# A change to a kernel

A Trainium2 kernel in raw Bass. Each change is traced through the code before it is run; then its result is given, and at the end why.

## The inputs

From the reference program:

~~~python
D_MODEL = 1024
BATCH = 1
SEQ = 512
DEPTH = 2
CHUNK = 64
N_A = max(1, DEPTH // 2)
N_B = DEPTH - N_A
GDN_HEADS = 8
GDN_HEAD_DIM = 128
GDN_WIDTH = GDN_HEADS * GDN_HEAD_DIM
CONV_WIDTH = 4
SB_HEADS = 16
SB_HEAD_DIM = 64
SB_WIDTH = SB_HEADS * SB_HEAD_DIM
Q_BLOCK = 128
EPS = 1e-6
DEPTH_2 = 1
HEAD_DIM = 64
MIX_WIDTH = D_MODEL
FOURIER_WIDTH = MIX_WIDTH // 2
ATTN_WIDTH = MIX_WIDTH - FOURIER_WIDTH
N_FOURIER_GROUPS = FOURIER_WIDTH // HEAD_DIM
N_SLOTS = ATTN_WIDTH // HEAD_DIM
DILATED_CONFIGS = ((128, 1), (512, 4), (2048, 16))
N_CFG = len(DILATED_CONFIGS)
N_ATTN_HEADS = N_SLOTS * N_CFG
QKV_WIDTH = N_ATTN_HEADS * HEAD_DIM
IN_WIDTH = 2 * FOURIER_WIDTH + 3 * QKV_WIDTH + ATTN_WIDTH
SPLIT_POINTS = tuple(int(p) for p in np.cumsum([FOURIER_WIDTH, FOURIER_WIDTH, QKV_WIDTH, QKV_WIDTH, QKV_WIDTH]))
NORM_EPS = 1e-6
MASK_VALUE = -1e30
_drawn_inputs = setup_inputs
def setup_inputs(seed=0):
    out = dict(first_inputs(seed))
    for name, value in second_inputs(seed + 1).items():
        if name != "x":
            out[name + "_2"] = value
    return out
def setup_inputs(seed=0):
    import zlib
    import numpy as np
    out = dict(_drawn_inputs(seed))
    spreads = {}
    factors = {'norm_g': 7.386,
     'b_ada': 2.792,
     'o_gain_a': 8.0,
     'kv_norm_g': 8.0,
     'b_ada_kv': 8.0,
     'k_gain': 8.0,
     'q_gain_b': 8.0,
     'norm_w_2': 6.51,
     'q_norm_w_2': 8.0,
     'k_norm_w_2': 8.0}
    for name, (base, spread) in spreads.items():
        noise = np.random.default_rng([zlib.crc32(name.encode()), seed]).standard_normal(out[name].shape)
        drawn = base * np.exp(spread * noise) if base else spread * noise
        out[name] = __import__('jax').numpy.asarray(drawn.astype(out[name].dtype))
    for name, factor in factors.items():
        out[name] = (out[name] * factor).astype(out[name].dtype)
    return out
~~~

## The kernel

This version passes the check below. Parts that the changes do not touch are left out, as marked.

~~~python
from contextlib import ExitStack
import numpy as np
import concourse.bass as bass
from concourse import mybir
F32 = mybir.dt.float32
F32R = mybir.dt.float32r
BF16 = mybir.dt.bfloat16
I32 = mybir.dt.int32
ALU = mybir.AluOpType
ACT = mybir.ActivationFunctionType
LN_EXP = "natural_log_exp_and_others"
T, D = 512, 1024
KD = D // 128
NT = T // 128
HG, CH = 8, 64
HB = 16
HS, NCLS = 8, 4
EPS = 1e-6
BIG = 1e30
LEVELS = [2, 4, 8, 16, 32]
_C = {}
_at = 0
for _name, _n in (("ident", 128), ("ones", 128), ("onesbd", 128), ("tri", 128), ("half0", 128), ("half1", 128),
                  ("decmask", 128), ("m1t", 128), ("lev", 64 * len(LEVELS)), ("negtri", 128), ("negones", 128), ("strict", 128),
                  ("band", 128), ("eps", 1), ("first32", 1)):
    _C[_name] = (_at, _at + _n)
    _at += _n
N_CST = _at
def constants():
# ... lines 30 to 33 left out
    def put(name, v):
        cst[:, _C[name][0]:_C[name][1]] = v
# ... lines 36 to 38 left out
    put("tri", same & (p <= c))
    put("half0", np.broadcast_to(p < CH, (128, 128)))
    put("half1", np.broadcast_to(p >= CH, (128, 128)))
    put("decmask", np.where(same & (p <= c), 0.0, -BIG))
    put("m1t", (p // 2 == c // 2) & (p < c))
# ... lines 44 to 51 left out
    put("eps", EPS)
    put("first32", p % 32 == 0)
    def dft(n):
        angle = 2 * np.pi * (np.outer(np.arange(n), np.arange(n)) % n) / n
        return np.cos(angle) / np.sqrt(n), np.sin(angle) / np.sqrt(n)
    cs, ss = dft(T)
    dft_t = np.stack([cs, ss], 1).astype(np.float32)
# ... lines 59 to 70 left out
    bias = np.stack([np.where(d[:, None, :] >= 0, -slopes[None, :, None] * d[:, None, :], -BIG)
                     for d in (dist_a, dist_b)])
    return {"cst": cst, "dft_t": dft_t, "dft_d": dft_d, "pick": pick.reshape(8, 512),
            "bias": bias.astype(np.float32)}
def mixer_stack(nc, x, c, norm_g, w_ada, b_ada, w_in_a, conv_w_a, a_log_a, dt_bias_a, o_gain_a, w_out_a,
                kv_norm_g, w_ada_kv, b_ada_kv, w_kv, k_gain, w_in_b, q_gain_b, w_out_b, norm_w_2, w_in_2,
                q_norm_w_2, k_norm_w_2, w_fourier_2, w_out_2, cst, dft_t, dft_d, pick, bias, out):
    ctx = ExitStack()
    with ctx:
        def sb(name, shape, dt=F32, scope=None):
            return (scope or ctx).enter_context(nc.sbuf_tensor(name, shape, dt))
        def sem(name):
            return ctx.enter_context(nc.semaphore(name))
        xT = sb("xT", [128, KD, T])
        raw = sb("raw", [128, 2, 2048])
        cs = sb("cs", [128, N_CST])
        cols1 = sb("cols1", [128, 104])
        cols2 = sb("cols2", [128, 122])
        mods = sb("mods", [128, 64])
        amul = sb("amul", [128, 3, KD])
        cact = sb("cact", [128, KD])
        arow = sb("arow", [128, 256])
        qcol = sb("qcol", [128, 16])
        gt = sb("gt", [128, 16, 32])
        bandbf = sb("bandbf", [128, 2, 128], BF16)
        nmx = sb("nmx", [128, 2, 4, HS])
        sme = sb("sme", [128, 2, 4, HS])
        def C(name):
            return cs[:, _C[name][0]:_C[name][1]]
        ident, ones, onesbd, tri = C("ident"), C("ones"), C("onesbd"), C("tri")
        epsc = C("eps")
        with ExitStack() as scope:
            whi = sb("whi", [128, 2, 2048], F32R, scope)
            wlo = sb("wlo", [128, 2, 2048], F32R, scope)
            with ExitStack() as s2:
                work4 = sb("work4", [128, 4, 512], F32, s2)
                tmpu = sb("tmpu", [128, 2, 512], F32, s2)
                rbuf = sb("rbuf", [128, 2, 512], F32, s2)
            with ExitStack() as s2:
                att = sb("att", [128, 3, 1280], F32, s2)
            with ExitStack() as s2:
                sc2 = sb("sc2", [128, 2, 512], F32, s2)
                p2 = sb("p2", [128, 2, 512], F32, s2)
# ... lines 114 to 128 left out
        hold = sb("hold", [128, 12288])
        assert hold is not None
        with ExitStack() as A:
            with ExitStack() as s2:
# ... lines 133 to 136 left out
            with ExitStack() as s2:
                XT = sb("XT", [128, HG, NT, 128], F32, s2)
# ... lines 139 to 155 left out
            V = sb("V", [128, NT, HG, 128], F32, A)
# ... lines 157 to 184 left out
                gf = sb("gf", [128, 4, T], F32, s2)
                pf = sb("pf", [128, NT, 2, 512], F32, s2)
                dfts = sb("dfts", [128, NT, 2, 512], F32, s2)
                wfs = sb("wfs", [64, 8, 64], F32, s2)
                dds = sb("dds", [64, 2, 128], F32, s2)
                wbd = sb("wbd", [128, 4, 2, 128], F32, s2)
            qB = sb("qB", [128, 8, T], F32, Cc)
            with ExitStack() as s2:
                st8 = sb("st8", [8, 8, T], F32, s2)
            kB = sb("kB", [128, 8, T], F32, Cc)
            with ExitStack() as s2:
                kA = sb("kA", [128, 4, T], F32, s2)
                vA = sb("vA", [128, 5, 512], F32, s2)
            with ExitStack() as s2:
                vB = sb("vB", [128, NCLS, 2, 512], F32, s2)
                picks = sb("picks", [8, 4, 128], F32, s2)
            pad_c = sb("pad_c", [128, 18 * 256], F32, Cc)
            biast = sb("biast", [128, 2, 2, 256], F32, Cc)
            vst = sb("vst", [128, 2, 512], F32, Cc)
        ps = ctx.enter_context(nc.psum_tensor("ps", [128, 8, 512], F32))
        dense = [ps[:, b, :] for b in range(4)]
        modps, modrow = ps[:, 7, 0:64], ps[:, 7, 128:384]
        baps = ps[:, 6, :]
        w2q, w2k, w2v = 1024, 2560, 4096
        blocks = ([(w_in_a[0], 512 * i, "ch") for i in range(6)] + [(w_in_a[0], 3072 + 512 * i, "t") for i in range(2)]
                  + [(w_out_a[0], 512 * i, "ch") for i in range(2)]
                  + [(w_kv, 512 * i, "ch") for i in range(2)] + [(w_kv, 1024 + 512 * i, "t") for i in range(2)]
                  + [(w_in_b[0], 512 * i, "ch") for i in range(4)] + [(w_out_b[0], 512 * i, "ch") for i in range(2)]
                  + [(w_in_2, 0, "ch"), (w_in_2, 512, "ch"), (w_in_2, 5632, "ch"),
                     (w_in_2, w2q, "ch"), (w_in_2, w2k, "ch"), (w_in_2, w2v, "t"),
                     (w_in_2, w2q + 512, "ch"), (w_in_2, w2q + 1024, "ch"),
                     (w_in_2, w2k + 512, "ch"), (w_in_2, w2k + 1024, "ch"),
                     (w_in_2, w2v + 512, "t"), (w_in_2, w2v + 1024, "t")]
                  + [(w_out_2, 512 * i, "t") for i in range(2)])
        (D_QKV, D_Z, D_OUTA, D_KB, D_VB, D_QB, D_ZB, D_OUTB, D_U, D_GF, D_GA, D_QA2, D_KA2, D_VA2, D_QB2, D_KB2, D_VB2,
         D_OUT2) = (0, 6, 8, 10, 12, 14, 16, 18, 20, 21, 22, 23, 24, 25, 26, 28, 30, 32)
        ada = ([(w_ada[0], 512 * i) for i in range(6)] + [(w_ada[1], 512 * i) for i in range(6)]
               + [(w_ada_kv, 512 * i) for i in range(4)])
        EARLY = 4
        order = ([("dense", d) for d in range(D_OUTA)]
                 + [("ada", a) for a in range(EARLY, 16)] + [("dense", d) for d in range(D_OUTA, len(blocks))])
        load_of = {what: r for r, what in enumerate(order)}
        def raw_ch(s):
            return raw[:, s, :].rearrange("p (k n) -> p k n", k=KD)
        def early(u):
            return (ada_a if u < 4 else ada_b)[:, u % 4, :].rearrange("p (k n) -> p k n", k=KD)
        halves = [sum(kind == "t" for _, _, kind in blocks[:d]) for d in range(len(blocks))]
        def unit_used(eng, d, s):
            if blocks[d][2] == "ch":
                eng.wait_ge(dense_full, 4 * d + 2 * s + 2)
            elif s == 0:
                eng.wait_ge(half_done, halves[d] + 1)
            else:
                eng.wait_ge(dense_full, 4 * d + 4)
        def unit(buf, s, kind):
            return buf[:, s, :].rearrange("p (k n) -> p k n", k=KD if kind == "ch" else KD // 2)
        SQ_A, SQ_GDN, SQ_B, SQ_KB, SQ_QB, SQ_C, SQ_QA2, SQ_KA2, SQ_QB2, SQ_KB2 = 0, 8, 24, 32, 40, 48, 56, 60, 64, 72
        G_A, G_GDN, G_B, G_KB, G_QB, G_C, G_QA2, G_KA2, G_QB2, G_KB2 = 0, 1, 17, 18, 26, 34, 35, 39, 43, 51
        def ssbank(g):
            return ps[:, 4 + g % 2, :]
        (cst_loaded, rows_loaded, x_loaded, small_loaded, cols_full, cols_ready, cact_ready, xt_full, xt_ready,
         ada_done, mods_ready, sq_ready, sq_used, ss_read, r_ready, u_ready, hhi_ready, hlo_ready, wba_split,
         ba_full) = (sem(n) for n in (
             "cst_loaded", "rows_loaded", "x_loaded", "small_loaded", "cols_full", "cols_ready", "cact_ready",
             "xt_full", "xt_ready", "ada_done", "mods_ready", "sq_ready", "sq_used", "ss_read", "r_ready", "u_ready",
             "hhi_ready", "hlo_ready", "wba_split", "ba_full"))
        ada_loaded = [sem(f"ada_loaded{u}") for u in range(2 * EARLY)]
        raw_loaded = [sem(f"raw_loaded{s}") for s in range(2)]
        hi_ready, lo_ready, half_done, dense_full = (sem(n) for n in ("hi_ready", "lo_ready", "half_done", "dense_full"))
# ... lines 254 to 271 left out
        (fc_loaded, wf_full, wbd_done, pf_full, pf_done, f_full, yf_done, va_zero, sco_full,
         sco_done, exp_done, pt_full, pt_done, wv_full, n_done, st_full, st_done, mixw_act, mixw_dve, pk_full, mixp_done,
         mixhi_done, mixlo_done, out2_done, stored) = (sem(n) for n in (
             "fc_loaded", "wf_full", "wbd_done", "pf_full", "pf_done", "f_full", "yf_done", "va_zero", "sco_full", "sco_done", "exp_done", "pt_full", "pt_done", "wv_full", "n_done", "st_full",
             "st_done", "mixw_act", "mixw_dve", "pk_full", "mixp_done", "mixhi_done", "mixlo_done", "out2_done", "stored"))
        bf_ready, mixt_done, row_done, mod_full = (sem(n) for n in ("bf_ready", "mixt_done", "row_done", "mod_full"))
        bat_done = sem("bat_done")
        v_moved = [sem(f"v_moved{s}") for s in range(2)]
# ... lines 280 to 283 left out
        def even(ap, b):
            return ap.rearrange("p i (n two b) -> p i n two b", two=2, b=b)[:, :, :, 0, :]
        def odd(ap, b):
            return ap.rearrange("p i (n two b) -> p i n two b", two=2, b=b)[:, :, :, 1, :]
        @block.sync
        def _(sp):
            def raw_free(r, s):
                what, n = order[r - 1]
                sp.wait_ge(ada_done if what == "ada" else lo_ready, 2 * n + s + 1)
            def load(r):
                what, n = order[r]
                for s in range(2):
                    if r:
                        raw_free(r, s)
                    if what == "dense" and blocks[n][2] == "t":
                        w, col, _ = blocks[n]
                        src = w[512 * s:512 * s + 512, col:col + 512].rearrange("(k p) n -> p k n", p=128)
                        dst = unit(raw, s, "t")
                    else:
                        w, col = ada[n] if what == "ada" else blocks[n][:2]
                        src = w[:, col + 256 * s:col + 256 * s + 256].rearrange("(k p) n -> p k n", p=128)
                        dst = raw_ch(s)
                    sp.dma_start(dst, src).then_inc(raw_loaded[s], 16)
            sp.dma_start(xnat[:, :, :], x[0].rearrange("(i p) n -> p i n", p=128)).then_inc(x_loaded, 16)
            for u in range(2 * EARLY):
                sp.dma_start(early(u), w_ada[0][:, 256 * u:256 * u + 256].rearrange("(k p) n -> p k n", p=128)
                             ).then_inc(ada_loaded[u], 16)
            load(0)
            with sp.Fori(1, 6) as i:
                for s in range(2):
                    sp.wait_ge(lo_ready, i * 2 + (s - 1))
                    src = w_in_a[0][:, bass.ds(i * 512 + 256 * s, 256)].rearrange("(k p) n -> p k n", p=128)
                    sp.dma_start(raw_ch(s), src).then_inc(raw_loaded[s], 16)
            for r in range(load_of["dense", 6], len(order)):
                load(r)
            for b in range(2):
                for t in range(NT):
                    sp.wait_ge(out2_done, 4 * b + t + 1)
                    sp.dma_start(out[0, 128 * t:128 * t + 128, 512 * b:512 * b + 512],
                                 qB[:, 4 * b + t, :]).then_inc(stored, 16)
            sp.wait_ge(stored, 16 * 2 * NT)
        @block.gpsimd
        def _(pool):
            def split_lo(d, s):
                pool.wait_ge(hi_ready, 2 * d + s + 1)
                pool.tensor_tensor(wlo[:, s, :], raw[:, s, :], whi[:, s, :].bitcast(F32),
                                   ALU.subtract).then_inc(lo_ready, 1)
# ... lines 331 to 337 left out
            for d in (D_Z, D_Z + 1):
                for s in range(2):
                    split_lo(d, s)
            identb = ident.unsqueeze(1).broadcast_to([128, 4, 128])
            def restore(p, lv, s):
                pool.tensor_copy(yib[:, s, lv % 2, :, :], identb).then_inc(yi_init, 1)
# ... lines 344 to 362 left out
            for t in range(NT):
                z = zs[:, t, :].rearrange("p (h n) -> p h n", h=HG)
                pool.tensor_tensor(z, z, ogain[:, :].unsqueeze(1).broadcast_to([128, HG, 128]),
                                   ALU.mult).then_inc(gz_done, 1)
            pool.wait_ge(gate_act, 9)
            for j in range(1, 2 * NT - 1):
                for g in range(2):
                    hs = slice(4 * g, 4 * g + 4)
                    pool.wait_ge(s_done, 2 * (j - 1) + g + 1)
                    decay = gt[:, 12 + j % 2, 8 * (j // 2) + 4 * g:8 * (j // 2) + 4 * g + 4]
                    pool.tensor_tensor(Sgl[:, hs, :], Sst[:, hs, :], decay.unsqueeze(2).broadcast_to([128, 4, 128]),
                                       ALU.mult).then_inc(sg_done, 1)
            for d in range(D_OUTA, D_OUTB):
# ... lines 376 to 387 left out
        def _(act):
            A = nc.scalar.activation
            def rowdma(dst, src):
                act.dma_start(dst, src).then_inc(rows_loaded, 16)
            def as_rows(v, k):
                return v.rearrange("(r p) -> r p", r=k)
            act.dma_start(cs[:, :], cst).then_inc(cst_loaded, 16)
            rowdma(rows[0:8, 0, :], as_rows(c[0], 8))
# ... lines 396 to 411 left out
            def split_hi(d, s):
                act.wait_ge(raw_loaded[s], 16 * (load_of["dense", d] + 1))
                if d:
                    unit_used(act, d - 1, s)
                A(whi[:, s, :], raw[:, s, :], ACT.Copy).then_inc(hi_ready, 1)
            def square(n, src):
                if n >= 4:
                    act.wait_ge(sq_used, n - 3)
                A(work4[:, n % 4, :], src, ACT.Square).then_inc(sq_ready, 1)
# ... lines 421 to 433 left out
            def root(g, summed, width):
                act.wait_ge(sq_used, summed)
                if g >= 2:
                    r_used(g - 2)
                A(rbuf[:, g % 2, :], ssbank(g), ACT.Ln, scale=1.0 / width, bias=epsc).then_inc(ss_read, 1)
                act.wait_ge(ss_read, g + 1)
                A(rbuf[:, g % 2, :], rbuf[:, g % 2, :], ACT.Exp, scale=-0.5).then_inc(r_ready, 1)
            def norm_hi(n, dst, shift):
                act.wait_ge(u_ready, n + 1)
                if shift is None:
                    A(dst, tmpu[:, n % 2, :], ACT.Copy).then_inc(hhi_ready, 1)
                else:
                    A(dst, tmpu[:, n % 2, :], ACT.Identity, bias=shift).then_inc(hhi_ready, 1)
            act.wait_ge(cols_ready, 1)
            A(cact[:, :], cols1[:, 0:8], ACT.Silu).then_inc(cact_ready, 1)
            nc.scalar.preload_act_table_set(LN_EXP)
            for k in range(KD):
# ... lines 451 to 462 left out
            def qkv_block(i):
                for s in range(2):
                    act.wait_ge(raw_loaded[s], (i + (load_of["dense", 0] + 2)) * 16)
                    act.wait_ge(dense_full, i * 4 + (2 * s + 2))
                    A(whi[:, s, :], raw[:, s, :], ACT.Copy).then_inc(hi_ready, 1)
                    for j in (2 * s, 2 * s + 1):
                        act.wait_ge(conv_done, i * 4 + (j + 1))
                        A(qkvT[:, bass.ds(i * 4 + j, 1), :].rearrange("p a n -> p (a n)"), work4[:, j, :],
                          ACT.Silu).then_inc(silu_done, 1)
# ... lines 472 to 475 left out
            def qk_norms(t0):
                for t in range(t0, t0 + 4):
                    square(SQ_GDN + t, qkvT[:, t, :])
                for t in range(t0, t0 + 4):
                    root(G_GDN + t, SQ_GDN + t + 1, 1)
            def z_silu(b):
                for t in range(NT):
                    act.wait_ge(dense_full, 4 * (D_Z + b) + t + 1)
                    A(zs[:, t, 512 * b:512 * b + 512], dense[t], ACT.Silu).then_inc(zs_done, 1)
# ... lines 485 to 556 left out
            def y_hi(i):
                for g in range(2):
                    n = 2 * i + g
                    act.wait_ge(y_tp, n + 1)
                    A(yA_hi[:, 4 * g:4 * g + 4, 128 * i:128 * i + 128],
                      ps[:, 6 + g, :].rearrange("p (h n) -> p h n", h=4), ACT.Copy).then_inc(yhi_done, 1)
# ... lines 563 to 571 left out
            def next_hi(d, s):
                if d + 1 < len(blocks):
                    split_hi(d + 1, s)
            def out_squares(d, base, n):
                for s in range(2):
                    next_hi(d, s)
                    for j in (2 * s, 2 * s + 1):
                        act.wait_ge(res_done, n + j + 1)
                        square(base + (n + j) % 8, xT[:, (n + j) % 8, :])
# ... lines 581 to 588 left out
            def row_squares(d, sq, src, n):
                for s in range(2):
                    next_hi(d, s)
                    for j in (2 * s, 2 * s + 1):
                        act.wait_ge(kq_done, n + j + 1)
                        square(sq + j, src(j))
            def roots(g, sq):
                for j in range(4):
                    root(g + j, sq + j + 1, 64)
            def copies(d, dst, done, func):
                for s in range(2):
                    next_hi(d, s)
                for j in range(4):
                    act.wait_ge(dense_full, 4 * d + j + 1)
                    A(dst(j), dense[j], func).then_inc(done, 1)
# ... lines 604 to 636 left out
            def head_logs(n):
                a = att[:, n % 3, :]
                act.wait_ge(qk_full, n + 1)
                if n >= 3:
                    act.wait_ge(pv_full, n - 2)
                A(a, logits(n % 2), ACT.Abs).then_inc(abs_done, 1)
                act.wait_ge(abs_done, n + 1)
                A(a, a, ACT.Exp, scale=-1.0).then_inc(e_done, 1)
                act.wait_ge(e_done, n + 1)
                A(a, a, ACT.Ln, bias=1.0).then_inc(l_done, 1)
            def head_weights(n):
                act.wait_ge(sfx_full, n + 1)
                A(att[:, n % 3, :], logits(n % 2), ACT.Exp).then_inc(wt_done, 1)
            def logits(s):
                return ps[:, 3 * s:3 * s + 3, :].rearrange("p b n -> p (b n)")[:, 0:1280]
            def yb_hi(kt):
                act.wait_ge(yb_done, kt + 1)
                A(yB_hi[:, kt, :], ybt[:, kt % 2, :], ACT.Copy).then_inc(ybhi_done, 1)
# ... lines 655 to 679 left out
            def v_tile(n, d, t, moves):
                act.wait_ge(dense_full, 4 * d + t + 1)
                if n >= 2:
                    act.wait_ge(v_moved[n % 2], v_count[n])
                A(vst[:, n % 2, :], dense[t], ACT.Copy).then_inc(v_done, 1)
                act.wait_ge(v_done, 8 + n + 1)
                for dst, src in moves(t, vst[:, n % 2, :]):
                    act.dma_start(dst, src).then_inc(v_moved[n % 2], 16)
            def moves_a(t, src):
                return [(vA[64:128, t, :], src[0:64, :]), (vA[0:64, t + 1, :], src[64:128, :])]
            def moves_b(cfg):
                return lambda t, src: [(vB[32 * t:32 * t + 32, r, cfg, :], src[r:128:4, :]) for r in range(NCLS)]
# ... lines 692 to 706 left out
            def bias_load(grp, hp):
                if hp >= 2:
                    act.wait_ge(sco_done, 32 * grp + 8 * (hp - 1))
                act.dma_start(biast[:, hp % 2, :, :], bias[grp, :, 2 * hp:2 * hp + 2, :]).then_inc(bias_loaded[hp % 2], 16)
# ... lines 711 to 728 left out
            def keep_sum(grp, hp, keep):
                act.wait_ge(wv_full, 16 * grp + 4 * hp + 4)
                A(keep[:, hp, :], ps[:, 6 + hp % 2, :], ACT.Copy).then_inc(n_done, 1)
# ... lines 732 to 777 left out
                act.wait_ge(mixp_done, hp + 1)
                A(mix_hi[:, 4 + hp, :], yst[:, hp % 2, :], ACT.Copy).then_inc(mixhi_done, 1)
            next_hi(D_OUT2, 0)
            next_hi(D_OUT2, 1)
        @block.vector
        def _(dve):
            STT, TT, copy = dve.scalar_tensor_tensor, dve.tensor_tensor, dve.tensor_copy
            dve.wait_ge(cst_loaded, 16)
            copy(bandbf[:, 0, :], ident)
            copy(bandbf[:, 1, :], C("band")).then_inc(bf_ready, 1)
            dve.wait_ge(cols_full, 1)
            copy(cols1[:, :], ps[:, 4, 0:104]).then_inc(cols_ready, 1)
            dve.wait_ge(cols_full, 2)
            copy(cols2[:, :], ps[:, 5, 0:122]).then_inc(cols_ready, 1)
            dve.wait_ge(cols_ready, 2)
            dve.tensor_scalar(qcol[:, 0:1], cols2[:, 121:122], 64.0 ** -0.5, None, ALU.mult).then_inc(bf_ready, 1)
            dve.tensor_scalar(qcol[:, 1:13], cols2[:, 96:108], 64.0 ** -0.5, None, ALU.mult).then_inc(bf_ready, 1)
            dve.wait_ge(wba_split, 1)
            TT(wba_lo[:, :, :], wba[:, :, :], wba_hi[:, :, :].bitcast(F32), ALU.subtract).then_inc(wba_split, 1)
            def ada_row(u):
                dve.wait_ge(ada_done, u + 1)
                copy(arow[:, :], modrow).then_inc(row_done, 1)
            for u in range(8):
                ada_row(u)
            dve.wait_ge(mod_full, 8)
            TT(mods[:, 0:16], modps[:, 0:16], cols1[:, 24:40], ALU.add).then_inc(mods_ready, 1)
            dve.wait_ge(mods_ready, 1)
            STT(amul[:, 0, :], mods[:, 8:16], 1.0, cols1[:, 8:16], ALU.add, ALU.mult).then_inc(mods_ready, 1)
            def norm(n0, g, mul, shift, hi, lo):
                dve.wait_ge(r_ready, g + 1)
                def low(k):
                    dve.wait_ge(hhi_ready, n0 + k + 1)
                    dve.wait_ge(u_ready, n0 + k + 1)
                    if shift is None:
                        TT(lo[:, k, :], tmpu[:, k % 2, :], hi[:, k, :].bitcast(F32), ALU.subtract).then_inc(hlo_ready, 1)
                    else:
                        STT(lo[:, k, :], tmpu[:, k % 2, :], mods[:, shift + k:shift + k + 1],
                            hi[:, k, :].bitcast(F32), ALU.add, ALU.subtract).then_inc(hlo_ready, 1)
                for k in range(KD):
                    if n0 + k >= 2:
                        dve.wait_ge(hlo_ready, n0 + k - 1)
                    STT(tmpu[:, k % 2, :], xT[:, k, :], mul[:, k:k + 1], rbuf[:, g % 2, :],
                        ALU.mult, ALU.mult).then_inc(u_ready, 1)
# ... lines 821 to 825 left out
            def conv_tile(i, j):
                y, src = work4[:, j, :], dense[j]
                def tap(n):
                    return cols2[:, bass.ds(i * 4 + (24 * n + j), 1)]
                dve.wait_ge(dense_full, i * 4 + (j + 1))
                dve.tensor_scalar(y, src, tap(3), None, ALU.mult).then_inc(conv_step, 1)
                for n in (1, 2):
                    dve.wait_ge(conv_step, i * 12 + (3 * j + n))
                    STT(y[:, n:], src[:, 0:T - n], tap(3 - n), y[:, n:], ALU.mult, ALU.add).then_inc(conv_step, 1)
                dve.wait_ge(conv_step, i * 12 + (3 * j + 3))
                STT(y[:, 3:], src[:, 0:T - 3], tap(0), y[:, 3:], ALU.mult, ALU.add).then_inc(conv_done, 1)
# ... lines 837 to 843 left out
            dve.wait_ge(ba_full, 1)
            copy(bat[:, :], ps[0:16, 6, :]).then_inc(bat_done, 1)
            def lengths(t0, t1):
                for t in range(t0, t1):
                    dve.wait_ge(r_ready, G_GDN + t + 1)
                    STT(qkvT[:, t, :], qkvT[:, t, :], 128.0 ** -0.5 if t < HG else 1.0, rbuf[:, (G_GDN + t) % 2, :],
                        ALU.mult, ALU.mult).then_inc(qkn_done, 1)
            dve.wait_ge(silu_done, 24)
            lengths(0, 4)
            def heads(ap):
                return ap.rearrange("p (i h) -> p i h", h=HG)
            ba = baps[:, 0:64].rearrange("p (i n) -> p i n", n=16)
            dve.wait_ge(ba_full, 2)
            dve.wait_ge(small_loaded, 64)
            TT(heads(gt[:, 0, :]), ba[:, :, 8:16], dtb[:, :].unsqueeze(1).broadcast_to([128, NT, HG]),
               ALU.add).then_inc(gate_dve, 1)
            copy(heads(gt[:, 1, :]), ba[:, :, 0:8]).then_inc(gate_dve, 1)
            dve.wait_ge(gate_act, 5)
            STT(gt[:, 15, :], gt[:, 0, :], 0.0, gt[:, 4, :], ALU.max, ALU.add).then_inc(gate_dve, 1)
            dve.wait_ge(gate_dve, 3)
            STT(heads(gt[:, 5, :]), heads(gt[:, 15, :]), -1.0, gt[:, 14, 0:8].unsqueeze(1).broadcast_to([128, NT, HG]),
                ALU.mult, ALU.mult).then_inc(gate_dve, 1)
            dve.tensor_scalar(gt[:, 3, :], gt[:, 3, :], 1.0, None, ALU.add).then_inc(gate_dve, 1)
# ... lines 867 to 871 left out
            dve.wait_ge(gate_pe, 4)
            copy(gt[:, 7, :], baps[:, 64:96]).then_inc(gate_dve, 1)
            dve.wait_ge(gate_dve, 8)
            TT(gt[:, 8, :], baps[:, 96:128], gt[:, 7, :], ALU.subtract).then_inc(gate_dve, 1)
            copy(gt[:, 12, :], baps[:, 128:160]).then_inc(gate_dve, 1)
            copy(gt[:, 13, :], baps[:, 160:192]).then_inc(gate_dve, 1)
            lengths(8, 16)
            rows_left = list(range(8, 32))
            def filler_row():
                if rows_left:
                    ada_row(rows_left.pop(0))
# ... lines 883 to 887 left out
                    def per_token(slot):
                        return heads(gt[:, slot, :])[:, :, h].unsqueeze(2).broadcast_to([128, NT, 128])
# ... lines 890 to 931 left out
            while rows_left:
                ada_row(rows_left.pop(0))
            dve.wait_ge(mod_full, 32)
            TT(mods[:, 16:64], modps[:, 16:64], cols1[:, 40:88], ALU.add).then_inc(mods_ready, 1)
            dve.wait_ge(mods_ready, 3)
            STT(amul[:, 1, :], mods[:, 56:64], 1.0, cols1[:, 88:96], ALU.add, ALU.mult).then_inc(mods_ready, 1)
            STT(amul[:, 2, :], mods[:, 32:40], 1.0, cols1[:, 16:24], ALU.add, ALU.mult).then_inc(mods_ready, 1)
            def gated(i):
                for g in range(2):
                    n = 2 * i + g
                    dve.wait_ge(or_done, 2 * n + 2)
                    dve.wait_ge(gz_done, i + 1)
                    for k in range(4):
                        h = 4 * g + k
                        m = STT(osb[:, h, :], osb[:, h, :], nmx[:, 0, g, k:k + 1], zs[:, i, 128 * h:128 * h + 128],
                                ALU.mult, ALU.mult)
                    m.then_inc(y_done, 1)
            def y_low(i):
                for g in range(2):
                    n = 2 * i + g
                    dve.wait_ge(yhi_done, n + 1)
                    ys = (slice(None), slice(4 * g, 4 * g + 4), slice(128 * i, 128 * i + 128))
                    TT(yA_lo[ys], ps[:, 6 + g, :].rearrange("p (h n) -> p h n", h=4), yA_hi[ys].bitcast(F32),
                       ALU.subtract).then_inc(ylo_done, 1)
            dve.wait_ge(w_evac, HG)
            for j in range(2 * NT):
# ... lines 958 to 965 left out
                if j < 2 * NT - 1:
                    for g in range(2):
# ... lines 968 to 970 left out
                        if j == 0:
                            copy(Sst[:, hs, :], su).then_inc(s_done, 1)
                        else:
                            dve.wait_ge(sg_done, 2 * (j - 1) + g + 1)
# ... lines 975 to 983 left out
            def residual(d, n, gate):
                for j in range(4):
                    m = (n + j) % 8
                    dve.wait_ge(dense_full, 4 * d + j + 1)
                    STT(xT[:, m, :], dense[j], mods[:, gate + m:gate + m + 1], xT[:, m, :],
                        ALU.mult, ALU.add).then_inc(res_done, 1)
# ... lines 990 to 994 left out
            def raw_rows(d, n, dst, classes=False):
                for j in range(4):
                    dve.wait_ge(dense_full, 4 * d + j + 1)
                    if classes:
                        copy(dst(j).rearrange("p (r a) -> p r a", r=NCLS),
                             dense[j].rearrange("p (a r) -> p r a", r=NCLS)).then_inc(kq_done, 1)
                    else:
                        copy(dst(j), dense[j]).then_inc(kq_done, 1)
            def gained(g, n, dst, gain):
                for j in range(4):
                    dve.wait_ge(r_ready, g + j + 1)
                    dve.wait_ge(kq_done, n + j + 1)
                    STT(dst(j), dst(j), gain(j), rbuf[:, (g + j) % 2, :], ALU.mult, ALU.mult).then_inc(kqn_done, 1)
# ... lines 1008 to 1014 left out
            def logits(s):
                return ps[:, 3 * s:3 * s + 3, :].rearrange("p b n -> p (b n)")[:, 0:1280]
            def yb(kt):
                dve.wait_ge(pv_full, 2 * kt + 2)
                if kt == 0:
                    dve.wait_ge(gate_done, 8)
                if kt >= 2:
                    dve.wait_ge(yblo_done, kt - 1)
                TT(ybt[:, kt % 2, :], ps[:, 6 + kt % 2, :], zsT[:, kt, :], ALU.mult).then_inc(yb_done, 1)
            def yb_low(kt):
                dve.wait_ge(ybhi_done, kt + 1)
                dve.wait_ge(yb_done, kt + 1)
                TT(yB_lo[:, kt, :], ybt[:, kt % 2, :], yB_hi[:, kt, :].bitcast(F32), ALU.subtract).then_inc(yblo_done, 1)
# ... lines 1028 to 1059 left out
            def window_scores(grp):
# ... lines 1061 to 1076 left out
                def transposed(n):
                    dve.wait_ge(pt_full, 16 * grp + n + 1)
                    if n >= 2:
                        dve.wait_ge(wv_full, 16 * grp + n - 1)
                    copy(pT2[:, n % 2, :], ps[:, 4 + n % 2, :]).then_inc(pt_done, 1)
                for n in range(16):
                    scores(n)
# ... lines 1084 to 1099 left out
            def mix_low(m, src):
                dve.wait_ge(mixhi_done, m + 1)
                TT(mix_lo[:, m, :], src, mix_hi[:, m, :].bitcast(F32), ALU.subtract).then_inc(mixlo_done, 1)
# ... lines 1103 to 1106 left out
            for b in range(4):
                dve.wait_ge(st_full, b + 1)
                if b < 2:
                    copy(st8[:, b, :], ps[0:8, b, :]).then_inc(st_done, 1)
                else:
                    copy(st8[:, b, :].rearrange("p (a r) -> p r a", r=NCLS),
# ... lines 1113 to 1144 left out
            for b in range(2):
                for t in range(NT):
                    dve.wait_ge(dense_full, 4 * (D_OUT2 + b) + t + 1)
                    copy(qB[:, 4 * b + t, :], dense[t]).then_inc(out2_done, 1)
        @block.tensor
        def _(pe):
            mm = pe.matmul
            def bank_free(d, j):
# ... lines 1153 to 1184 left out
                elif d == D_OUT2:
                    pe.wait_ge(mixp_done, 4)
                else:
                    pe.wait_ge(out2_done, j + 1)
            def three(out, pairs, start=True, stop=True):
                n = 3 * len(pairs)
                for which, (a, b) in enumerate(((0, 0), (0, 1), (1, 0))):
                    for k, (l, r) in enumerate(pairs):
                        at = which * len(pairs) + k
                        last = mm(out, l[a], r[b], start=start and at == 0, stop=stop and at == n - 1)
                return last
            def products_ch(s, m, h):
                hi, lo = unit(whi, s, "ch"), unit(wlo, s, "ch")
                cols = slice(128 * m, 128 * m + 128)
                return three(dense[2 * s + m], [((hi[:, k, cols], lo[:, k, cols]), (h[0][:, k, :], h[1][:, k, :]))
                                                for k in range(KD)])
            def dense_unit(d, s, h, residual=None):
                kind = blocks[d][2]
                pe.wait_ge(lo_ready, 2 * d + s + 1)
                if kind == "ch":
                    for m in range(2):
                        bank_free(d, 2 * s + m)
                        products_ch(s, m, h).then_inc(dense_full, 1)
                    return
                hi, lo = unit(whi, s, "t"), unit(wlo, s, "t")
                for t in range(NT):
# ... lines 1211 to 1213 left out
                    last = three(dense[t], [((h[0][:, 4 * s + k, ts], h[1][:, 4 * s + k, ts]), (hi[:, k, :], lo[:, k, :]))
                                            for k in range(4)], start=s == 0, stop=s == 1)
                    if s == 1 and residual is not None:
                        for c in range(4):
                            last = mm(dense[t][:, 128 * c:128 * c + 128], xT[:, 4 * residual + c, ts], ident,
# ... lines 1219 to 1226 left out
                for m in range(2):
                    bank_free(d, m)
                for k in range(KD):
                    pe.wait_ge(hhi_ready, n0 + k + 1)
                    for m in range(2):
                        cols = slice(128 * m, 128 * m + 128)
                        mm(dense[m], hi[:, k, cols], h[0][:, k, :], start=k == 0, stop=False)
                        mm(dense[m], lo[:, k, cols], h[0][:, k, :], start=False, stop=False)
                for k in range(KD):
                    pe.wait_ge(hlo_ready, n0 + k + 1)
                    for m in range(2):
                        last = mm(dense[m], hi[:, k, 128 * m:128 * m + 128], h[1][:, k, :],
                                  start=False, stop=k == KD - 1)
                        if k == KD - 1:
                            last.then_inc(dense_full, 1)
            def dense_block(d, h):
                for s in range(2):
                    dense_unit(d, s, h)
            def ada_columns(u):
                pe.wait_ge(row_done, u + 1)
                for m in range(2):
                    last = mm(modps[:, 2 * u + m:2 * u + m + 1], arow[:, 128 * m:128 * m + 128], C("first32"),
                              start=True, stop=True)
                last.then_inc(mod_full, 1)
            def ada_unit(a, s):
                u = 2 * a + s
                if u not in (0, 8):
                    ada_columns(u - 1)
                if a < EARLY:
                    pe.wait_ge(ada_loaded[u], 16)
                    src = early(u)
                else:
                    pe.wait_ge(raw_loaded[s], 16 * (load_of["ada", a] + 1))
                    src = raw_ch(s)
                for k in range(KD):
                    last = mm(modrow[32 * (k % 4):32 * (k % 4) + 32, :], cact[:, k:k + 1].broadcast_to([128, 32]),
                              src[:, k, :], start=k < 4, stop=k >= 4)
                last.then_inc(ada_done, 1)
            def sums(n, g, stat, first=True, last=True):
                pe.wait_ge(sq_ready, n + 1)
                if first and g >= 2:
                    pe.wait_ge(ss_read, g - 1)
                mm(ssbank(g), stat, work4[:, n % 4, :], start=first, stop=last).then_inc(sq_used, 1)
            def norm_sums(n0, g, ks):
                for k in ks:
                    sums(n0 + k, g, ones, k == 0, k == KD - 1)
            def head_sums(n0, g0):
                for j in range(4):
                    sums(n0 + j, g0 + j, onesbd)
            pe.wait_ge(cst_loaded, 16)
            pe.wait_ge(rows_loaded, 16 * 13)
            pe.transpose(ps[:, 4, 0:104], rows[0:104, 0, :], ident[0:104, 0:104]).then_inc(cols_full, 1)
            pe.transpose(ps[:, 5, 0:122], rows[0:122, 1, :], ident[0:122, 0:122]).then_inc(cols_full, 1)
            pe.wait_ge(x_loaded, 16)
            pe.wait_ge(cols_ready, 2)
            for k in range(KD):
                if k >= 4:
                    pe.wait_ge(xt_ready, k - 3)
                for i in range(NT):
                    last = pe.transpose(dense[k % 4][:, 128 * i:128 * i + 128], xnat[:, i, 128 * k:128 * k + 128], ident)
# ... lines 1287 to 1291 left out
            for a in range(4):
                for s in range(2):
                    ada_unit(a, s)
            ada_columns(7)
            hA = (hA_hi, hA_lo)
            first_unit(D_QKV, hA, 0)
# ... lines 1298 to 1304 left out
            def gdn_sums(t0):
                for t in range(t0, t0 + 4):
                    sums(SQ_GDN + t, G_GDN + t, ones)
# ... lines 1308 to 1326 left out
            def filler():
                if fill:
                    ada_unit(*fill.pop(0))
            for p in range(HG // 2):
                for s in range(2):
# ... lines 1332 to 1335 left out
                    elif s == 0:
                        pe.wait_ge(w_evac, 2 * p)
                    else:
                        pe.wait_ge(k_evac, 2 * h)
                    for i in range(NT):
# ... lines 1341 to 1347 left out
                    if p == 0:
                        pe.wait_ge(zs_done, 8)
                        pe.wait_ge(ss_read, G_B)
                    else:
                        pe.wait_ge(x_evac, 20 * p)
                    for i in range(NT):
# ... lines 1354 to 1370 left out
                for lv, b in enumerate(LEVELS):
                    for s in range(2):
                        h = 2 * p + s
                        pe.wait_ge(x_evac, 20 * p + (s + 1 if lv == 0 else 2 + 4 * (lv - 1) + 2 * s + 2))
                        if lv == 0:
                            pe.wait_ge(nt_done, h + 1)
# ... lines 1377 to 1413 left out
            def y_transposes(i):
                for g in range(2):
                    n = 2 * i + g
                    pe.wait_ge(y_done, n + 1)
                    if i:
                        pe.wait_ge(ylo_done, n - 1)
                    for k in range(4):
                        last = pe.transpose(ps[:, 6 + g, 128 * k:128 * k + 128], osb[:, 4 * g + k, :], ident)
                    last.then_inc(y_tp, 1)
# ... lines 1423 to 1466 left out
            def out_projection(d, h, n0, g):
                dense_block(d, h)
                dense_unit(d + 1, 0, h)
                norm_sums(n0, g, range(4))
                dense_unit(d + 1, 1, h)
                norm_sums(n0, g, range(4, 8))
# ... lines 1473 to 1495 left out
            def logit_cols(s, at, width):
                return ps[:, 3 * s + at // 512, at % 512:at % 512 + width]
            def qk(n):
                s, kt, rs = n % 2, n // 2, slice(64 * (n % 2), 64 * (n % 2) + 64)
                if n >= 2:
                    pe.wait_ge(wt_done, n - 1)
                for j in (0, 1, 3, 2):
                    last = mm(logit_cols(s, off[j], 512 - 128 * j), kTb[rs, kt, 128 * j:128 * j + 128],
                              qTb[rs, kt, 128 * j:512], start=j != 3, stop=True, skip_group_check=True)
                last.then_inc(qk_full, 1)
            def suffix_sums(n):
                s = n % 2
                pe.wait_ge(nlk_masked, n + 1)
                for j in range(NT):
                    for later in range(j, NT):
                        width = 512 - 128 * later
                        mm(logit_cols(s, off[j] + 128 * (later - j), width), C("negtri" if later == j else "negones"),
                           nlk[:, s, off[later]:off[later] + width], start=False, stop=True, skip_group_check=True)
                    last = mm(logit_cols(s, off[j], 128), bandbf[:, 0, :], bandbf[:, 1, :], start=False, stop=True,
                              skip_group_check=True)
                last.then_inc(sfx_full, 1)
            def weighted(n):
                s, kt, rs = n % 2, n // 2, slice(64 * (n % 2), 64 * (n % 2) + 64)
                pe.wait_ge(wt_done, n + 1)
                if kt >= 2 and n % 2 == 0:
                    pe.wait_ge(yb_done, kt - 1)
                for j in range(NT):
                    last = mm(ps[rs, 6 + kt % 2, 128 * j:512], Vb[:, j, 64 * n:64 * n + 64],
                              att[:, n % 3, off[j]:off[j] + 512 - 128 * j], start=j == 0, stop=True, skip_group_check=True)
                last.then_inc(pv_full, 1)
# ... lines 1526 to 1589 left out
                def transposes(n):
                    pe.wait_ge(exp_done, 32 * grp + 2 * n + 2)
                    if n >= 2 or grp:
                        pe.wait_ge(pt_done, 16 * grp + n - 1)
                    for k in range(4):
                        last = pe.transpose(ps[:, 4 + n % 2, 128 * k:128 * k + 128], p2[:, n % 2, 128 * k:128 * k + 128],
                                            ident)
                    last.then_inc(pt_full, 1)
# ... lines 1598 to 1656 left out
_INS = ['x', 'c', 'norm_g', 'w_ada', 'b_ada', 'w_in_a', 'conv_w_a', 'a_log_a', 'dt_bias_a', 'o_gain_a', 'w_out_a',
        'kv_norm_g', 'w_ada_kv', 'b_ada_kv', 'w_kv', 'k_gain', 'w_in_b', 'q_gain_b', 'w_out_b', 'norm_w_2', 'w_in_2',
        'q_norm_w_2', 'k_norm_w_2', 'w_fourier_2', 'w_out_2']
_TABLES = ['cst', 'dft_t', 'dft_d', 'pick', 'bias']
def kernel(**inputs):
# ... lines 1662 to 1666 left out
    for name in _INS + _TABLES:
        a = np.ascontiguousarray(inputs[name] if name in _INS else tables[name])
        arrays[f"in_{name}_dram"] = a
        args.append(nc.dram_tensor(f"in_{name}_dram", a.shape, F32, kind="ExternalInput").ap())
    args.append(nc.dram_tensor("out_0_dram", (1, T, D), F32, kind="ExternalOutput").ap())
# ... lines 1672 to 1675 left out
~~~

## The check

Each version is built for the chip and then run in the instruction-level simulator with its race detector on. The run must end, and the outputs must be finite and agree with the reference within bounds. A version can fail by a data race, a semaphore race, a deadlock, NaN or inf, wrong values, a read of memory that it has not written, or a refusal by the build. The simulator fills memory that was never written with NaN and refuses most reads of bytes that still belong to an earlier tile.

## Change 1, to the kernel above

~~~diff
--- before.py
+++ after.py
@@ -89,7 +89,7 @@
         mods = sb("mods", [128, 64])
         amul = sb("amul", [128, 3, KD])
         cact = sb("cact", [128, KD])
-        arow = sb("arow", [128, 256])
+        arow = sb("arow", [128, 2, 256])
         qcol = sb("qcol", [128, 16])
         gt = sb("gt", [128, 16, 32])
         bandbf = sb("bandbf", [128, 2, 128], BF16)
@@ -203,7 +203,7 @@
             vst = sb("vst", [128, 2, 512], F32, Cc)
         ps = ctx.enter_context(nc.psum_tensor("ps", [128, 8, 512], F32))
         dense = [ps[:, b, :] for b in range(4)]
-        modps, modrow = ps[:, 7, 0:64], ps[:, 7, 128:384]
+        modps = ps[:, 7, 0:64]
         baps = ps[:, 6, :]
         w2q, w2k, w2v = 1024, 2560, 4096
         blocks = ([(w_in_a[0], 512 * i, "ch") for i in range(6)] + [(w_in_a[0], 3072 + 512 * i, "t") for i in range(2)]
@@ -226,6 +226,8 @@
         load_of = {what: r for r, what in enumerate(order)}
         def raw_ch(s):
             return raw[:, s, :].rearrange("p (k n) -> p k n", k=KD)
+        def modrow(u):
+            return ps[:, 7 if u >= 2 * EARLY else 5 + u % 2, 128:384]
         def early(u):
             return (ada_a if u < 4 else ada_b)[:, u % 4, :].rearrange("p (k n) -> p k n", k=KD)
         halves = [sum(kind == "t" for _, _, kind in blocks[:d]) for d in range(len(blocks))]
@@ -305,6 +307,8 @@
                         dst = raw_ch(s)
                     sp.dma_start(dst, src).then_inc(raw_loaded[s], 16)
             sp.dma_start(xnat[:, :, :], x[0].rearrange("(i p) n -> p i n", p=128)).then_inc(x_loaded, 16)
+            sp.wait_ge(x_loaded, 16)
+            sp.wait_ge(rows_loaded, 16 * 13)
             for u in range(2 * EARLY):
                 sp.dma_start(early(u), w_ada[0][:, 256 * u:256 * u + 256].rearrange("(k p) n -> p k n", p=128)
                              ).then_inc(ada_loaded[u], 16)
@@ -796,7 +800,9 @@
             TT(wba_lo[:, :, :], wba[:, :, :], wba_hi[:, :, :].bitcast(F32), ALU.subtract).then_inc(wba_split, 1)
             def ada_row(u):
                 dve.wait_ge(ada_done, u + 1)
-                copy(arow[:, :], modrow).then_inc(row_done, 1)
+                if u >= 2:
+                    dve.wait_ge(mod_full, u - 1)
+                copy(arow[:, u % 2, :], modrow(u)).then_inc(row_done, 1)
             for u in range(8):
                 ada_row(u)
             dve.wait_ge(mod_full, 8)
@@ -1245,12 +1251,12 @@
             def ada_columns(u):
                 pe.wait_ge(row_done, u + 1)
                 for m in range(2):
-                    last = mm(modps[:, 2 * u + m:2 * u + m + 1], arow[:, 128 * m:128 * m + 128], C("first32"),
+                    last = mm(modps[:, 2 * u + m:2 * u + m + 1], arow[:, u % 2, 128 * m:128 * m + 128], C("first32"),
                               start=True, stop=True)
                 last.then_inc(mod_full, 1)
             def ada_unit(a, s):
                 u = 2 * a + s
-                if u not in (0, 8):
+                if u > 2 * EARLY:
                     ada_columns(u - 1)
                 if a < EARLY:
                     pe.wait_ge(ada_loaded[u], 16)
@@ -1259,9 +1265,11 @@
                     pe.wait_ge(raw_loaded[s], 16 * (load_of["ada", a] + 1))
                     src = raw_ch(s)
                 for k in range(KD):
-                    last = mm(modrow[32 * (k % 4):32 * (k % 4) + 32, :], cact[:, k:k + 1].broadcast_to([128, 32]),
+                    last = mm(modrow(u)[32 * (k % 4):32 * (k % 4) + 32, :], cact[:, k:k + 1].broadcast_to([128, 32]),
                               src[:, k, :], start=k < 4, stop=k >= 4)
                 last.then_inc(ada_done, 1)
+                if 0 < u < 2 * EARLY:
+                    ada_columns(u - 1)
             def sums(n, g, stat, first=True, last=True):
                 pe.wait_ge(sq_ready, n + 1)
                 if first and g >= 2:
~~~

### Trace

1. The hunks in order.
- `arow` grows from `[128, 256]` to `[128, 2, 256]`, 1024 more bytes per partition.
- `modrow` stops being an AP on bank 7.
- `def modrow(u)` gives bank `5 + u % 2` for u < 8 and bank 7 from u = 8, columns 128:384.
- The sync queue gains waits on `x_loaded` (16) and `rows_loaded` (208) before the eight early loads.
- `ada_row` gains a wait `mod_full >= u - 1` for u >= 2, reads `modrow(u)` and writes slot `u % 2`.
- `ada_columns` reads slot `u % 2`.
- In `ada_unit`, the leading `ada_columns(u - 1)` now runs only for u > 8. Its matmuls target `modrow(u)`, and for u = 1..7 `ada_columns(u - 1)` follows them.

2. Space. The permanent buffers ahead of `hold` come to 45648 bytes (xT 16384, raw 16384, cs 1858 * 4 = 7432, gt 2048, arow 1024, the rest 2376). `hold` is 12288 * 4 = 49152, exactly whi + wlo + work4 + tmpu + rbuf (16384 + 16384 + 8192 + 4096 + 4096). The old sum of sizes is therefore 94800 bytes and the new one 95824. Phase A's buffers are mostly left out, so no peak can be formed. Does the growth disturb the overlay at `hold`? `arow` is allocated before both, so the scoped buffers and `hold` move together by 1024. The printed lines show nothing pinned to an absolute address. An overflow in phase A stays a small open risk.

3. Names and operands. `EARLY = 4` is set before `def modrow(u)`, and the visible uses in `ada_row` and `ada_unit` both call it. `modrow(u)` is `[128, 256]` inside one bank: 1024 bytes starting at byte 512 of 2048. `arow[:, u % 2, :]` is `[128, 256]` in SBUF, so the copy's shapes agree. The stationary slice `arow[:, u % 2, 128 * m:128 * m + 128]` is `[128, 128]` and `first32` is `[128, 1]`; the output is one fp32 column, as before.

4. New sync waits: can they never be met? `x_loaded` is raised by the `xnat` DMA issued just above. `rows_loaded` is raised by 16 in each `rowdma` on the Activation queue, and the tensor engine already waits for `16 * 13`, so 208 is reached in the passing code. Could an Activation row load depend on the early loads? The first is issued right after the `cst` load; lines 396 to 411 are left out. The chain known to follow is rows, then `cols_full`, then `cols_ready`, and only then `act.wait_ge(cols_ready, 1)`. The tensor engine transposes rows before it waits for any `ada_loaded`, so that printed chain needs nothing from the sync queue. The waits demand full counts, for `rows_loaded` that of all 13 DMAs, which is what these shared increments, unordered among themselves, require. They only delay the weight loads; `ada_unit` still waits `ada_loaded[u] >= 16`.

5. Banks 5 and 6 at first use. Who used bank 5 before? The `cols2` transpose wrote `ps[:, 5, 0:122]` and the vector engine copied it with the second `cols_ready` increment. The tensor engine executes `pe.wait_ge(cols_ready, 2)` before the x transposes, so unit 0 writes bank 5 after that read. The x transposes use `dense[k % 4]`, banks 0 to 3. The first norm has G_A = 0, so `ssbank(0)` is bank 4; its `Ln` read by ScalarE cannot collide with 5 or 6. Lines 1287 to 1291 are left out, but `norm_sums(…, G_A, …)` can only address bank 4. Bank 6 has no printed user this early.

6. Early trips by hand.
- u = 0: matmuls to bank 5, `ada_done` = 1, no columns. Vector copies bank 5 to slot 0, `row_done` = 1.
- u = 1: matmuls to bank 6, possibly during the copy of bank 5, which is a different bank. `ada_done` = 2. `ada_columns(0)` waits `row_done >= 1`, reads slot 0, writes bank 7 columns 0 and 1, `mod_full` = 1.
- u = 2: bank 5 again. Was its read finished? `ada_columns(0)` waited for `row_done >= 1` earlier in the same queue, so yes. Vector needs `ada_done >= 3` and `mod_full >= 1` before rewriting slot 0, exactly the completion of `ada_columns(0)`.
- u = 5: bank 6, last read for u = 3; `ada_columns(3)` at the end of unit 4 waited for `row_done >= 4`. Vector row 5 waits `mod_full >= 4`, which `ada_columns(3)` raises.
- u = 7: bank 6, then `ada_columns(6)` waits `row_done >= 7`. Vector row 7 waits `mod_full >= 6`, from `ada_columns(5)` in unit 6. The explicit `ada_columns(7)` gives `mod_full` = 8.

7. Is there a cycle? Row u needs `ada_columns(u - 2)`, which needs row u - 2; unit u needs row u - 2 through the preceding columns. Across indices, every dependency points to a smaller one, except that for u = 1..7 columns u - 1 stand behind unit u in the tensor queue, and unit u needs only row u - 2; within one index the order is unit, row, columns. `mod_full` is raised only by in-order tensor matmuls, so a threshold names one increment.

8. Accumulation bits. In each unit, k = 0..3 start in four separate quadrants and k = 4..7 accumulate there. Nothing else starts in bank 5 or 6 between them, since `ada_columns` comes after k = 7 and writes bank 7. In bank 7, starting a one-column result clears bits but not data, so earlier finished columns survive. The Trainium skill's PSUM page says a `first_mm` clears bits over the bank by quadrant and leaves bytes unwritten by the matmul intact.

9. Bank 7 reads. Vector waits `mod_full >= 8` before `TT(mods[:, 0:16], modps[:, 0:16], …)`. Early vector rows no longer touch bank 7, so `ada_columns` cannot meet one there. The next bank 7 matmul printed after column 7 is from unit 8. `first_unit` waits for `hhi_ready`, which needs the norm and its mods; parts of both are unseen, but their position is unchanged.

10. Hand-over of banks 5 and 6. Do g = 1 sums into bank 5, which have no `ss_read` wait, race a row copy? `ada_columns(7)` waited for `row_done >= 8`, so all early copies are complete. The same wait covers the `ba` results in bank 6. Both follow later in the tensor queue.

11. Late trips. Unit 8 writes bank 7 without columns, as before. Row 8 waits `mod_full >= 7`, already true, and writes slot 0. Unit 9 first runs `ada_columns(8)`, waiting `row_done >= 9`, then overwrites bank 7 after that copy. Row 9 waits `mod_full >= 8` and uses slot 1. A middle trip, u = 20: `ada_columns(19)` waits `row_done >= 20`, then matmuls; row 20 needs `mod_full >= 19`, raised by `ada_columns(18)` in unit 19. For u = 31, row 31 needs 30, raised by `ada_columns(29)` in unit 30. The visible calls yield columns 0..7 and 8..30; the closing call for 31 lies in left-out lines, needed equally by the unchanged `mod_full >= 32`.

12. Weighing. No fault is met first. The riskiest new access is unit u + 2 writing bank `5 + u % 2` behind the vector copy; `pe.wait_ge(row_done, u + 1)` inside the preceding `ada_columns(u)` closes it. The slot reuse of `arow` is closed by `dve.wait_ge(mod_full, u - 1)`. Remaining doubt lies in the unseen phase A space and hidden early bank users. The forecast is a pass.

Verdict before the run: it passes the check (chance of passing: 90 in 100).

### Result

The version passed the check.

## Why change 1 passed

A near version failed with a data race:

~~~text
PsumBankConflict: PSUM bank conflict (core 0): DVE READ(ps) and the earlier PE WRITE(ps) both use PSUM bank 7, partitions 0-31, and nothing orders them: the earlier instruction is PE instruction #60 and engine DVE is only synchronized with PE instructions through #58.
Prior Instruction I-4133 :  PE Matmult out=[dt.float32@ps_set+3585:[[4096, 128], [1, 1]]] in=[dt.float32@cs_set+1857:[[1858, 128], [1, 1]], dt.float32@arow_set+128:[[512, 128], [1, 128]]] start_tensor_calc=True stop_tensor_calc=True tile_size=(128, 128) tile_position=(0, 0)  update:S[mod_full]++1
[cut]
~~~

From that version to this one:

~~~diff
--- before.py
+++ after.py
@@ -228,5 +228,5 @@
             return raw[:, s, :].rearrange("p (k n) -> p k n", k=KD)
         def modrow(u):
-            return ps[:, 7 if u >= 2 * EARLY else 6 + u % 2, 128:384]
+            return ps[:, 7 if u >= 2 * EARLY else 5 + u % 2, 128:384]
         def early(u):
             return (ada_a if u < 4 else ada_b)[:, u % 4, :].rearrange("p (k n) -> p k n", k=KD)
@@ -309,4 +309,5 @@
             sp.dma_start(xnat[:, :, :], x[0].rearrange("(i p) n -> p i n", p=128)).then_inc(x_loaded, 16)
             sp.wait_ge(x_loaded, 16)
+            sp.wait_ge(rows_loaded, 16 * 13)
             for u in range(2 * EARLY):
                 sp.dma_start(early(u), w_ada[0][:, 256 * u:256 * u + 256].rearrange("(k p) n -> p k n", p=128)
@@ -800,4 +801,6 @@
             def ada_row(u):
                 dve.wait_ge(ada_done, u + 1)
+                if u >= 2:
+                    dve.wait_ge(mod_full, u - 1)
                 copy(arow[:, u % 2, :], modrow(u)).then_inc(row_done, 1)
             for u in range(8):
~~~

The change issues `ada_columns(u - 1)` at the end of unit u, while the vector engine may already be copying `modrow(u)`. Those columns always write bank 7 through `modps`, so no early row may lie there. `5 + u % 2` puts the rows in banks 5 and 6.

The near version had `6 + u % 2`, so odd rows sat in bank 7. Its message shows this. `ps_set+3585` is 7 * 512 + 1, column 1 of bank 7, and `arow_set+128` is slot 0, m = 1. That is the second matmul of `ada_columns(0)`, PE #60. DVE is synchronized through #58, which fits the last matmul of unit 1, reached by `dve.wait_ge(ada_done, u + 1)`. The reader is therefore likely `copy(arow[:, u % 2, :], modrow(u))` with u = 1.

The other two differences do not order that pair: `if u >= 2` skips row 1, and the `rows_loaded` wait is on the sync queue. The rule comes from the message, and the Trainium skill's PSUM page agrees: two engines on one bank and quadrant need an order, even at different columns.

Reuse of banks 5 and 6 is held by `pe.wait_ge(row_done, u + 1)`, reached for u - 2 before unit u issues.

On a chip. No chip run of this version is shown, and a pass in the simulator leaves that open.

The trace in hindsight. The forecast was right. Step 9 decides it: early rows left bank 7, where `ada_columns` writes. Steps 5, 6 and 10 close the entry to banks 5 and 6, their reuse and their hand-over. Recounted: 45648, 94800 and 95824 bytes, and the semaphore values of units 2, 5, 7, 20 and 31.

Step 12 credits slot reuse to the `mod_full` wait. It does hold, but `ada_done >= u + 1` already implies it, because `ada_columns(u - 2)` precedes unit u and matmuls complete in order. Step 12 also ranks the bank reuse as riskiest, whereas the near version broke on bank 7.

Steps 2, 4, 5, 9 and 11 rested partly on left-out lines. The pass settles the phase A space, the hidden early bank users and the closing columns for 31 as far as the check goes.

To carry over. When a reorder lets TensorE issue the previous unit's matmuls while VectorE copies the current unit's result, compare the two by PSUM bank and quadrant, not by column, beginning with the first trip that a guarded wait skips.
